# A change to a kernel

A Trainium2 kernel in raw Bass. Each change is traced through the code before it is run; then its result is given, and at the end why.

## The inputs

From the reference program:

~~~python
D_MODEL = 1024
BATCH = 1
SEQ = 2048
DEPTH = 1
DEC_BATCH = 1
DEC_SEQ = 64
PAST_LEN = 256
CHUNK = 64
N_META = 16
HEAD_DIM = 64
SWA_HEADS = 8
SWA_KV_HEADS = 2
SWA_GROUP = SWA_HEADS // SWA_KV_HEADS
WINDOW = 128
WINDOW_CHUNKS = WINDOW // CHUNK
DIFF_HEADS = 4
DIFF_V_DIM = 2 * HEAD_DIM
SWA_Q_W = SWA_HEADS * HEAD_DIM
SWA_KV_W = SWA_KV_HEADS * HEAD_DIM
DIFF_QK_W = DIFF_HEADS * 2 * HEAD_DIM
DIFF_V_W = DIFF_HEADS * DIFF_V_DIM
PROJ_W = SWA_Q_W + 2 * SWA_KV_W + 2 * DIFF_QK_W + DIFF_V_W
MIX_W = SWA_Q_W + DIFF_V_W
D_FF = -(-8 * D_MODEL // (3 * 256)) * 256
ROPE_THETA = 10000.0
NORM_EPS = 1e-6
Q_BLOCK = 128
ATTN_SCALE = HEAD_DIM ** -0.5
kernel_name = 'hymba_swa_sink_diff_attn_stream_step'
_drawn_inputs = setup_inputs
def setup_inputs(seed: int = 0) -> dict:
    key = jax.random.key(seed)
    ks = jax.random.split(key, 24)
    nrm = jax.random.normal
    f32 = jnp.float32
    swa_rows = min(WINDOW, PAST_LEN)
    return {
        'x_prompt': nrm(ks[0], (BATCH, SEQ, D_MODEL), f32),
        'x_sample': nrm(ks[1], (DEC_BATCH, DEC_SEQ, D_MODEL), f32),
        'cache_swa_k': nrm(ks[2], (DEPTH, DEC_BATCH, N_META + swa_rows, SWA_KV_HEADS, HEAD_DIM), f32),
        'cache_swa_v': nrm(ks[3], (DEPTH, DEC_BATCH, N_META + swa_rows, SWA_KV_HEADS, HEAD_DIM), f32),
        'cache_diff_k': nrm(ks[4], (DEPTH, DEC_BATCH, N_META + PAST_LEN, DIFF_HEADS, 2, HEAD_DIM), f32),
        'cache_diff_v': nrm(ks[5], (DEPTH, DEC_BATCH, N_META + PAST_LEN, DIFF_HEADS, DIFF_V_DIM), f32),
        'meta_tokens': nrm(ks[6], (N_META, D_MODEL), f32),
        'norm_mix_g': 1.0 + 0.02 * nrm(ks[7], (DEPTH, D_MODEL), f32),
        'w_in': nrm(ks[8], (DEPTH, D_MODEL, PROJ_W), f32) * D_MODEL ** -0.5,
        'attn_sinks': 0.5 * nrm(ks[9], (DEPTH, SWA_HEADS), f32),
        'lambda_q1': 0.1 * nrm(ks[10], (DEPTH, HEAD_DIM), f32),
        'lambda_k1': 0.1 * nrm(ks[11], (DEPTH, HEAD_DIM), f32),
        'lambda_q2': 0.1 * nrm(ks[12], (DEPTH, HEAD_DIM), f32),
        'lambda_k2': 0.1 * nrm(ks[13], (DEPTH, HEAD_DIM), f32),
        'subln_g': 1.0 + 0.02 * nrm(ks[14], (DEPTH, DIFF_V_DIM), f32),
        'w_out': nrm(ks[15], (DEPTH, MIX_W, D_MODEL), f32) * MIX_W ** -0.5,
        'norm_ffn_g': 1.0 + 0.02 * nrm(ks[16], (DEPTH, D_MODEL), f32),
        'w_gate': nrm(ks[17], (DEPTH, D_MODEL, D_FF), f32) * D_MODEL ** -0.5,
        'w_up': nrm(ks[18], (DEPTH, D_MODEL, D_FF), f32) * D_MODEL ** -0.5,
        'w_down': nrm(ks[19], (DEPTH, D_FF, D_MODEL), f32) * D_FF ** -0.5,
        'final_norm_g': 1.0 + 0.02 * nrm(ks[20], (D_MODEL,), f32),
    }
def setup_inputs(seed=0):
    import zlib
    import numpy as np
    out = dict(_drawn_inputs(seed))
    spreads = {}
    factors = {'attn_sinks': 26.12,
     'lambda_q1': 8.0,
     'subln_g': 5.259,
     'norm_ffn_g': 4.312,
     'final_norm_g': 8.667}
    for name, (base, spread) in spreads.items():
        noise = np.random.default_rng([zlib.crc32(name.encode()), seed]).standard_normal(out[name].shape)
        drawn = base * np.exp(spread * noise) if base else spread * noise
        out[name] = __import__('jax').numpy.asarray(drawn.astype(out[name].dtype))
    for name, factor in factors.items():
        out[name] = (out[name] * factor).astype(out[name].dtype)
    return out
~~~

## The kernel

This version passes the check below. Parts that the changes do not touch are left out, as marked.

~~~python
import math
from contextlib import ExitStack
import numpy as np
import concourse.bass as bass
from concourse import mybir
f32 = mybir.dt.float32
f16 = mybir.dt.float16
bf16 = mybir.dt.bfloat16
i32 = mybir.dt.int32
ACT = mybir.ActivationFunctionType
ALU = mybir.AluOpType
AX = mybir.AxisListType
RMAX = bass.bass_isa.ReduceOp.max
P = 128
D = 1024
KC = D // P
SEQ = 2048
META = 16
DEC = 64
# ... lines 20 to 23 left out
GRP = HS // KVS
HDIF = 4
HC = 2 * HDIF
VD = 2 * HD
# ... lines 28 to 31 left out
PROJ = 2304
NT = SEQ // P
TS = NT
NTT = NT + 1
# ... lines 36 to 40 left out
NKT = NT + 4
VW = VD + 1
WCH = 1408
class Prog:
    def __init__(self, nc, dram, ctx):
        self.nc, self.dram, self.ctx, self.sems = nc, dram, ctx, []
    def sb(self, name, shape, dt, ctx=None):
        return (ctx or self.ctx).enter_context(self.nc.sbuf_tensor(name, shape, dt))
    def ps(self, name, shape, dt, ctx):
        return ctx.enter_context(self.nc.psum_tensor(name, shape, dt))
    def sem(self, name):
        self.sems.append(self.nc.alloc_semaphore(name=name))
# ... lines 53 to 96 left out
        self.bank, self.before = {}, {}
# ... lines 98 to 113 left out
def phase_project(g, KV, WHL, K1, VH, VL):
    nc, dram = g.nc, g.dram
    with ExitStack() as ctx:
# ... lines 117 to 143 left out
        W32 = KV[:, 0:2 * KC * PROJ].bitcast(f32).rearrange("p (k n) -> p k n", k=KC)
# ... lines 145 to 166 left out
        at = (3 + NKT + 8) * HC * P + HC * (HD + 2)
# ... lines 168 to 173 left out
        SP = [g.ps(f"ws_ps{n}", [P, 512], f32, ctx) for n in range(2)]
# ... lines 175 to 192 left out
        s_ok, e_ok, pl_ok, av_ok, d_step, f_step, o_out = (
# ... lines 194 to 198 left out
        w_in = [s(f"w_chunk_in{k}") for k in range(KC)]
# ... lines 200 to 209 left out
        rows = lambda j: slice(tile_at(j) * P, (tile_at(j) + 1) * P)
        z_stores = lambda j: 16 * (0 if j < 0 else 8 + 2 * j + (2 if j == NT else 0))
        INIT = 17
        with nc.Block() as block:
            @block.sync
            def _(sp):
                def load_x(j):
                    if j:
                        sp.wait_ge(lo_ok, j)
                    sp.dma_start(X[:, :], dram["x"][rows(j), :]).then_inc(x_in, 16)
                def load_cs(j):
                    if j > 1:
                        sp.wait_ge(rot_mul, 5 * (j - 1))
                    sp.dma_start(CS[j % 2][:, :], dram["cos_sin"][rows(j), :]).then_inc(cs_in[j % 2], 16)
# ... lines 224 to 242 left out
                def store_ql(j):
                    sp.wait_ge(qld_ok, j + 1)
                    sp.dma_start(g.ql[rows(j), :], QLD.rearrange("p h d -> p (h d)")).then_inc(ql_stored, 16)
                def store_q1(j):
                    sp.wait_ge(qd_out, j + 1)
                    sp.dma_start(g.q1[rows(j), :].rearrange("p (h d) -> p h d", h=HS), QO).then_inc(q1_stored, 16)
                def store_out(j, kv):
# ... lines 250 to 253 left out
                    sp.dma_start(g.mix[rows(j), c], rows_out(j)[:, c]).then_inc(ao_stored[kv], 16)
# ... lines 255 to 267 left out
                def load_cached(n, at, r):
                    for name, a, b in (("cache_diff_k", 0, HDIF), ("cache_diff_v", HDIF, 2 * HDIF)):
                        src = dram[name].rearrange("a b r h c d -> (a b r) (h c d)" if name[-1] == "k"
                                                   else "a b r h d -> (a b r) (h d)")
                        sp.dma_start(CT[0:r, a:b, :], src[at:at + r, :].rearrange("p (h e) -> p h e", e=VD)).then_inc(cache_in[n], 16)
                def load_w_out(m):
# ... lines 274 to 277 left out
                    for n in range(2):
                        r = slice((m + n) * P, (m + n + 1) * P)
                        sp.dma_start(WB[n], dram["w_out"][0, r, :].rearrange("p (a n) -> p a n", a=8)).then_inc(wo_in[n], 16)
                xv = [slice(XV_AT * HDIF * VW, (XV_AT + 3) * HDIF * VW), slice(tail, tail + 3 * HDIF * VW)]
                def store_cached():
# ... lines 283 to 285 left out
                    sp.dma_start(g.xk.rearrange("p (h n) -> p h n", h=HC), K1[:, :, XK_AT * P:(XK_AT + 3) * P]).then_inc(x_stored, 16)
                    for n, V in enumerate((VH, VL)):
                        sp.dma_start(g.xv[n], V[:, xv[0]]).then_inc(x_stored, 16)
                def load_sample_q():
                    sp.dma_start(Q1D[0][:, :, 0:P], g.q1[rows(0), :].rearrange("p (h n) -> p h n", n=P)).then_inc(g.q_in[0], 16)
                    sp.dma_start(QLDF[0][:, 0, :, 0:HD], g.ql[rows(0), :].rearrange("p (h d) -> p h d", d=HD)).then_inc(g.ql_in[0], 16)
                def load_sample():
                    sp.wait_ge(z_ok, 6 * NTT)
                    sp.wait_ge(x_stored, 48)
                    sp.dma_start(K1C, g.xk.rearrange("p (h n) -> p h n", h=HC)).then_inc(g.kc_in, 16)
                    load_sample_q()
                    sp.dma_start(K2D[0:HD, :, NTT * P:NKT * P], g.xk.rearrange("p (h n) -> p h n", h=HC)[0:HD, :, :]).then_inc(g.k2_in[0], 16)
                    sp.wait_ge(kt_out, NT)
                    sp.dma_start(K2D[0:HD, :, NT * P:NTT * P], K1[0:HD, :, NT * P:NTT * P]).then_inc(g.k2_in[0], 16)
                    sp.dma_start(K2D[HD:HD + 2, :, :].rearrange("p h n -> p (h n)").rearrange("p (m n) -> p m n", n=P),
                                 CM[:, :].unsqueeze(1).broadcast_to([2, HC * NKT, P])).then_inc(g.k2_in[0], 16)
# ... lines 302 to 311 left out
                for k in range(KC):
                    sp.dma_start(W32[:, k, :], dram["w_in"][0, k * P:(k + 1) * P, :]).then_inc(w_in[k], 16)
# ... lines 314 to 409 left out
            def _(dve):
# ... lines 411 to 494 left out
                def keys_max_out(j):
                    dve.wait_ge(kw_out, j + 2)
                    if j > 2:
                        dve.wait_ge(s_ok, 4 * (j - 3) + 4)
# ... lines 499 to 584 left out
                def weight_max():
                    for k in range(KC):
                        dve.wait_ge(w_in[k], 16)
# ... lines 588 to 704 left out
            def _(act):
                def squares(j):
# ... lines 707 to 709 left out
                    nc.scalar.activation(NH.bitcast(bf16), X[:, :], ACT.Square, scale=D ** -0.5, accum_out=ST[:, 0:1]).then_inc(stat_ok, 1)
# ... lines 711 to 765 left out
                def keys_out(j):
                    act.wait_ge(kwt_ok, j + 1)
                    if j > 2:
                        act.wait_ge(s_ok, 4 * (j - 3) + 4)
# ... lines 770 to 775 left out
                    elif j < NT:
                        if j > 1:
                            act.wait_ge(s_ok, 4 * (j - 2) + 4)
# ... lines 779 to 782 left out
                def wqT_out(j):
                    act.wait_ge(qwt_ok, j + 1)
                    if j > 1:
                        act.wait_ge(s_ok, 4 * (j - 2) + 4)
# ... lines 787 to 802 left out
                def q2T_out(j):
                    act.wait_ge(q2t_ok, j + 1)
                    if j:
                        act.wait_ge(s_ok, 4 * (j - 1) + 4)
# ... lines 807 to 811 left out
                def exps(j, u):
                    S = SP[u % 2][:, :].rearrange("p (h n) -> p h n", h=GRP)
                    act.wait_ge(s_ok, 4 * j + u + 1)
# ... lines 815 to 833 left out
                def weight_hi(n):
                    for k in range(KC):
                        c = slice(384 * n, 384 * (n + 1))
                        nc.scalar.activation(WH[:, k, c], W32[:, k, c], ACT.Copy, scale=GM[:, k:k + 1]).then_inc(wh_ok, 1)
# ... lines 838 to 905 left out
            def _(pe):
# ... lines 907 to 973 left out
                def scores(j, u):
# ... lines 975 to 982 left out
                    nc.tensor.matmul(SP[u % 2][:, :], KW2[j % WRING][:, kv, c], Q2[:, h, :], start=False, stop=True).then_inc(s_ok, 1)
# ... lines 984 to 1072 left out
                    if now:
                        product(j, 5)
                    if one and now:
                        q2T(j - 1)
                keep_busy(64)
LAG = 3
# ... lines 1079 to 1084 stand in the diff
META_LO = slice(META_ROWS - META, META_ROWS)
class Unit:
    def __init__(self, k, g, c, kind, blocks, rows, parts, cols, buf):
        self.k, self.g, self.c, self.kind, self.blocks, self.rows, self.parts, self.cols, self.buf = (
            k, g, c, kind, blocks, rows, parts, cols, buf)
class Group:
    def __init__(self, index, stage, n, h):
        self.index, self.stage, self.n, self.h = index, stage, n, h
# ... lines 1093 to 1132 left out
class DiffPlan:
    def __init__(self):
        order = [NT // 4] + list(range(NT // 4))
        self.groups = [Group(4 * s + h, s, n, h) for s, n in enumerate(order) for h in range(HDIF)]
        self.units, self.first, self.last = [], [], {}
# ... lines 1138 to 1140 left out
        for gr in self.groups:
            self.first.append(len(self.units))
            for c in range(2):
                fulls = 0
                every = slice(0, P)
                for kind, blocks, rows, parts, cols in unit_shapes(gr):
# ... lines 1147 to 1152 left out
                    self.units.append(Unit(k, gr, c, kind, blocks, rows, parts, cols, buf))
# ... lines 1154 to 1156 left out
                    pool = wide and fulls % 4 in POOL_FULL or gr.frame and rows == every and len(blocks) > 1
# ... lines 1158 to 1163 left out
        self.first.append(self.K)
        self.stage_first = [self.first[4 * s] for s in range(len(order))] + [self.K]
        self.pieces = [list(max_pieces(gr)) for gr in self.groups]
        self.place_pieces()
    def place_pieces(self):
# ... lines 1169 to 1177 left out
        self.at = [[] for _ in range(self.K)]
        done, i = 0.0, 0
        target = 0.0
        for k in range(self.K):
            slope = 0.0
            for g in range(1, len(self.groups)):
                end = self.first[g] - 6
                if end >= k and self.release(self.groups[g].stage) <= end:
                    slope = max(slope, (cum[g - 1] - done) / (T[end + 1] - T[k]))
            target = max(target, done) + slope * w[k]
            while i < len(todo):
                p = todo[i]
                must = self.first[p.g.index] - 6 <= k
                if not must and (done + p.cost / 2 > target or self.release(p.g.stage) > k):
                    break
                self.at[k].append(p)
# ... lines 1194 to 1210 left out
        for k in range(self.K):
            for p in self.at[k]:
# ... lines 1213 to 1215 left out
            if k + 4 in self.first[1:-1]:
                transposes(self.first.index(k + 4))
        for g in self.pieces:
            g[-1].group_end = max(p.no for p in g)
    def release(self, stage):
        return 0 if stage < 2 else self.stage_first[stage - 1] + 4
    def starts(self, k):
        return self.first.index(k) if k in self.first[1:-1] else None
def phase_differential(g, WHL, K1, VH, VL):
    nc, dram = g.nc, g.dram
    plan = DiffPlan()
    units, groups, K = plan.units, plan.groups, plan.K
    with ExitStack() as ctx:
        K1C, K2, Q1, QL = diff_views(WHL)
        Q2 = [g.sb(f"dqT_lo_max{n}", [HD + 2, 2, 4 * P], f16, ctx) for n in range(2)]
# ... lines 1231 to 1234 left out
        PH = {b: g.sb(f"dp_hi_{b[0]}{b[1]}", [P, w], f16, ctx) for b, w in widths.items()}
        PL = {b: g.sb(f"dp_lo_{b[0]}{b[1]}", [P, w], f16, ctx) for b, w in widths.items() if b[0] != "meta"}
        K1M = g.sb("meta_k_copies", [P, HC, META_ROWS], f16, ctx)
        K2M = g.sb("meta_k2_copies", [HD + 2, HC, META_ROWS], f16, ctx)
        VM = g.sb("meta_v_stack", [META_ROWS, HDIF * VW], f16, ctx)
# ... lines 1240 to 1250 left out
        SP = [g.ps(f"ds_ps{n}", [P, 512], f32, ctx) for n in range(2)]
# ... lines 1252 to 1255 left out
        (zero_ok, t2_ok, q2_out, mx_ok, red_ok, m_ok, m_step, s_ok, e_ok, pl_ok, pool_lo_ok, av_ok, r_step, o_out,
# ... lines 1257 to 1263 left out
        keys1 = lambda hc, at, n: K1C[:, hc, at - NTT * P:at - NTT * P + n] if at >= NTT * P else K1[:, hc, at:at + n]
        vt = lambda V, t, h, rows: V[rows, (t * HDIF + h) * VW:(t * HDIF + h + 1) * VW]
        n_stages = len(plan.stage_first) - 1
        q_loads = lambda stage: 16 * sum(groups[4 * x].nq for x in range(stage + 1) if (x - stage) % 2 == 0)
        ratio_at = {plan.last[gr.index, c] + LAG + 1: (gr, c) for gr in groups for c in range(2)}
        square_sum_at = {plan.last[gr.index, 1] + LAG + 3: gr for gr in groups}
        scale_at = {plan.last[gr.index, 1] + LAG + 5: gr for gr in groups}
        END = K + LAG + 6
        with nc.Block() as block:
            @block.sync
            def _(sp):
                def load_q1(stage):
                    gr = groups[4 * stage]
                    for q in range(gr.nq):
                        r = (gr.tile0 + q) * P
                        sp.dma_start(Q1[stage % 2][:, :, q * P:(q + 1) * P],
                                     g.q1[r:r + P, :].rearrange("p (h n) -> p h n", n=P)).then_inc(q_in[stage % 2], 16)
                def load_ql(stage):
                    gr = groups[4 * stage]
                    for q in range(gr.nq):
                        r = (gr.tile0 + q) * P
                        sp.dma_start(QL[stage % 2][:, q, :, 0:HD], g.ql[r:r + P, :].rearrange("p (h d) -> p h d", d=HD))\
                            .then_inc(ql_in[stage % 2], 16)
# ... lines 1287 to 1290 left out
                meta_v = slice(TS * HDIF * VW, (TS + 1) * HDIF * VW)
# ... lines 1292 to 1299 left out
                for stage in range(n_stages):
                    for h in range(HDIF):
                        if h == HDIF - 1 and stage + 2 < n_stages:
                            sp.wait_ge(s_ok, plan.stage_first[stage + 1])
                            load_q1(stage + 2)
                            sp.wait_ge(t2_ok, 4 * stage + 4)
                            if stage == 0:
# ... lines 1307 to 1312 stand in the diff
            @block.gpsimd
            def _(pool):
                nc.gpsimd.memset(VM[:, :], 0.0).then_inc(vm_zero, 1)
                nc.gpsimd.memset(CO[:, 1:2], EPS).then_inc(const_ok, 1)
                nc.gpsimd.tensor_tensor(CO[:, 2:3], col(S_A), col(S_A), ALU.mult).then_inc(const_ok, 1)
                pool.wait_ge(const_ok, 2)
                nc.gpsimd.tensor_tensor(CO[:, 0:1], CO[:, 2:3], CO[:, 1:2], ALU.mult).then_inc(const_ok, 1)
                pool.wait_ge(zero_ok, 5)
                def p_lo(u):
                    pool.wait_ge(e_ok, u.k + 1)
                    r = u.rows
# ... lines 1324 to 1338 left out
                for k in range(END):
                    if k < K and plan.by_pool[k]:
# ... lines 1341 to 1346 left out
            def _(dve):
# ... lines 1348 to 1352 left out
                def reduce_piece(p):
                    dve.wait_ge(mx_ok, p.no + 1)
                    for rows, (a, b), q, n, slot in p.outs:
                        out = MP_[rows, p.g.index % AHEAD, q:q + n, p.c, slot:slot + 1]
                        if n == 1:
                            last = nc.vector.tensor_reduce(out[:, 0, :], MB[p.bank][rows, a:b], AX.X, ALU.max)
                        else:
                            w = META + CH
                            last = nc.vector.tensor_reduce(
                                out, MB[p.bank][rows, 0:n * w].rearrange("p (q n) -> p q n", n=w)[:, :, a:b], AX.X, ALU.max)
                    last.then_inc(red_ok, 1)
                def maxima(gr):
                    q, hc, Q = slice(0, gr.nq), slice(2 * gr.h, 2 * gr.h + 2), QL[gr.stage % 2]
                    M = MX[gr.index % 2]
                    dve.wait_ge(red_ok, plan.pieces[gr.index][-1].group_end + 1)
# ... lines 1368 to 1370 left out
                    if gr.stage > 1:
                        dve.wait_ge(t2_ok, 4 * gr.stage - 4)
# ... lines 1373 to 1379 left out
                def p_lo(u):
                    dve.wait_ge(e_ok, u.k + 1)
                    r = u.rows
# ... lines 1383 to 1385 left out
                def ratio(gr, c):
                    x = gr.index % 2
                    per, banks = min(2, gr.nq), (gr.nq + 1) // 2
                    dve.wait_ge(av_ok, plan.last[gr.index, c] + 1)
                    O = OP[c][:, 0:banks, 0:per * VW].rearrange("p b (q e) -> p b q e", q=per)
                    R = [RD[:, n, 0:gr.nq].rearrange("p (b q) -> p b q", b=banks) for n in range(3)]
                    wide = [P, banks, per, VD]
                    nc.vector.reciprocal(R[c].unsqueeze(3), O[:, :, :, VD:VW]).then_inc(r_step, 1)
# ... lines 1394 to 1454 left out
            def _(act):
                def q2T_out(gr):
                    act.wait_ge(t2_ok, gr.index + 1)
                    if gr.index > 1:
                        act.wait_ge(s_ok, plan.first[gr.index - 1])
                    src = MB[plan.q2_bank[gr.index]][0:HD + 2, 0:gr.nq * P].bitcast(f16).rearrange("p (c n) -> p c n", c=2)
                    nc.scalar.activation(Q2[gr.index % 2][:, :, 0:gr.nq * P], src, ACT.Copy).then_inc(q2_out, 1)
                def exps(u):
                    act.wait_ge(s_ok, u.k + 1)
                    if plan.prev[u.k] is not None:
                        act.wait_ge(av_ok, plan.prev[u.k] + 1)
# ... lines 1466 to 1471 left out
                def copy_meta_keys(out, src):
                    meta = src[:, :, TS * P + DEC:TS * P + DEC + META].unsqueeze(2)
                    nc.scalar.activation(out[:, :, :].rearrange("p h (r n) -> p h r n", n=META),
                                         meta.broadcast_to([out.shape[0], HC, META_COPIES, META]), ACT.Copy).then_inc(km_ok, 1)
# ... lines 1476 to 1486 left out
            def _(pe):
# ... lines 1488 to 1498 left out
                def q2T(gr):
                    pe.wait_ge(m_ok, gr.index + 1)
                    pe.wait_ge(ql_in[gr.stage % 2], q_loads(gr.stage))
# ... lines 1502 to 1508 left out
                def scores(u):
# ... lines 1510 to 1514 left out
                    if u.k in plan.stage_first:
                        stage = plan.stage_first.index(u.k)
                        if stage < 3:
                            pe.wait_ge(k2_in[stage], (48, 16, 16)[stage])
                    hc = 2 * gr.h + u.c
                    if u.kind == "meta":
                        pe.wait_ge(km_ok, 2)
                        out = SP[u.k % 2][0:META_ROWS, :]
                        nc.tensor.matmul(out, K1M[:, hc, :], Q1[gr.stage % 2][:, hc, :], start=True, stop=False)
                        nc.tensor.matmul(out, K2M[:, hc, :], Q2[gr.index % 2][:, u.c, :], start=False, stop=True).then_inc(s_ok, 1)
                        return
                    for t, at, q, n in u.blocks:
                        out = SP[u.k % 2][:, at:at + n * P]
                        nc.tensor.matmul(out, keys1(hc, t * P, P), Q1[gr.stage % 2][:, hc, q * P:(q + n) * P],
# ... lines 1529 to 1531 left out
                    last.then_inc(s_ok, 1)
                def values(u):
                    pe.wait_ge(pool_lo_ok if plan.by_pool[u.k] else pl_ok, plan.lo_count[u.k])
# ... lines 1535 to 1537 left out
                    first = u.k == plan.first[gr.index] or u.k - 1 == plan.last[gr.index, 0]
                    if first and gr.index:
                        pe.wait_ge(o_out, 2 * gr.index - 1 + u.c)
                    r = u.rows
                    if u.kind == "meta":
                        pe.wait_ge(vm_in, 48)
                        for q in range(gr.nq):
                            last = nc.tensor.matmul(OP[u.c][:, q // 2, (q % 2) * VW:(q % 2 + 1) * VW],
                                                    PH[u.buf][0:META_ROWS, q * P:(q + 1) * P], VM[:, gr.h * VW:(gr.h + 1) * VW],
# ... lines 1547 to 1549 left out
                    for t, at, q0, n in u.blocks:
                        for q in range(q0, q0 + n):
                            out = OP[u.c][:, q // 2, (q % 2) * VW:(q % 2 + 1) * VW]
                            ph, pl = (B[u.buf][r, at + (q - q0) * P:at + (q - q0 + 1) * P] for B in (PH, PL))
                            lead = first and q % 2 == 0
                            nc.tensor.matmul(out, ph, vt(VH, t, gr.h, r), start=lead, stop=False, skip_group_check=True)
                            nc.tensor.matmul(out, ph, vt(VL, t, gr.h, r), start=False, stop=False, skip_group_check=True)
                            last = nc.tensor.matmul(out, pl, vt(VH, t, gr.h, r), start=False,
                                                    stop=u.k == plan.last[gr.index, u.c], skip_group_check=True)
# ... lines 1559 to 1561 left out
                for p in plan.pieces[0]:
# ... lines 1563 to 1567 left out
                for k in range(K + LAG):
                    if k + 2 < K:
                        scores(units[k + 2])
                    for p in plan.at[k] if k < K else ():
                        if p.g.stage > seen:
                            seen = p.g.stage
                            pe.wait_ge(q_in[seen % 2], q_loads(seen))
                        max_piece(p)
                    nxt = plan.starts(k + 4)
# ... lines 1577 to 1583 left out
PAIRS = FF // (2 * P)
# ... lines 1585 to 1587 left out
HALF = (4 * P, 4 * P + DEC // 2)
NC7 = 7 * KC // 2
# ... lines 1590 to 1598 left out
D_PAIRS = PAIRS - 1
# ... lines 1600 to 1603 left out
def down_slots():
    def phase(first, second):
        for tp in (0, 2):
            for q in (tp, tp + 1):
                yield first[0], first[1], q, True, first[2]
# ... lines 1609 to 1612 left out
SLOTS = down_slots()
# ... lines 1614 to 1624 left out
    return (4, 0) if q == 8 else (5 + (q - Q0) // 2, (q - Q0) % 2)
def turn_at(q, n):
    k = 2 * q + n - 5 if q < Q0 else 2 * (q - Q0) + n + 15
    if k < 0 or k == 15:
        return None
    return k // 4, k % 4
def turn_column(u):
    if u < 4:
        return u * P, P
    return (4 * P, DEC // 2) if u == 4 else ((u - 5) * P, P)
def phase_output_ffn(g, U, H, N):
    nc, dram = g.nc, g.dram
    with ExitStack() as ctx:
# ... lines 1638 to 1644 stand in the diff
        SH, SL = (at16(48128, D), at16(29696, D)), (at16(49152, D), at16(30720, D))
        mt = lambda at: [at16(at + 1024 * n, KC * P).rearrange("p (k n) -> p k n", k=KC) for n in range(2)]
        MT = ((mt(50176), mt(52224)), (mt(31744), mt(33792)))
        NF = (at32(23552, D), at32(25600, D))
        NHL = ((at16(4096, 3584), at16(7680, 3584)), (at16(37888, 3584), at16(41472, 3584)))
        TC = (at32(11264, 2048), at32(45056, 2048))
        SQJ = (at16(27648, D).bitcast(bf16), at16(53504, D).bitcast(bf16))
        GN, GB = at32(51456, D), at32(54528, D)
        slot = lambda s_, h: at16(SLOT_AT[s_] + 1024 * h, 1024).rearrange("p (a n) -> p a n", a=8)
        F = at32(15360, 4096).rearrange("p (c w k n) -> p c w k n", c=2, w=2, k=4)
        quad = lambda r, c: F[:, c, :, :, r * P:(r + 1) * P].rearrange("p w k n -> p (w k) n")
        XS = [at32(29696 + 2048 * n, 1024).rearrange("p (a n) -> p a n", a=8) for n in range(3)]
        XS.append(at32(49408, 1024).rearrange("p (a n) -> p a n", a=8))
        S_OPS = (quad(0, 0), quad(0, 1), XS[1], XS[3], XS[0], quad(1, 1), XS[2])
        DW = [at32(23552 + 2048 * f, D) for f in range(2)]
        DH, DL = (at16(at, 2 * D).rearrange("p (f n) -> p f n", f=2) for at in (27648, 35840))
        AH, AL = (at16(at, 2176).rearrange("p (f n) -> p f n", f=2) for at in (37888, 40064))
        A1 = lambda i, h, o, c, w: at16(14336 + 7424 * (i % 2) + 3712 * h + 512 * o + c, w)
        A1S = lambda i, h: at16(14336 + 7424 * (i % 2) + 3712 * h + 3584, DEC * 2).rearrange("p (f n) -> p f n", f=2)
        DH1, DL1 = (at16(at, 2 * D).rearrange("p (f n) -> p f n", f=2) for at in (37888, 39936))
        WT = [at16(41984 + 1024 * k, 1024).rearrange("p (h n) -> p h n", h=2) for k in range(4)]
        TX, TY, TZ = (at32(53504 + 1024 * n, 512) for n in range(3))
        T_OF = (TY, TX, TZ, TX)
        def temp(n, k, w):
            if n < PAIRS:
                return at32(42240 + 1024 * k, w)
            if (n - PAIRS) % 2 == 0:
                return at32(29696 + 576 * k, w)
            return at32((46080 + 576 * k) if k < 9 else (36032 + 576 * (k - 9)), w)
        SI = lambda n, w: temp(n, 0, w)
        P1 = lambda n, x, w: temp(n, 1 + x, w)
        U2 = lambda n, x, w: temp(n, 3 + x, w)
        U3 = lambda n, x, w: temp(n, 5 + x, w)
        SUM = lambda n, k, w: temp(n, 7 + k, w)
        NV = [[N[:, h * NC7 * HALF[e]:(h + 1) * NC7 * HALF[e]].rearrange("p (c n) -> p c n", c=NC7) for h in range(2)]
              for e in range(2)]
        ST = g.sb("h_stats", [P, 8], f32, ctx)
        FS = g.sb("final_stats", [P, 3, NTT], f32, ctx)
        PS = g.sb("pair_scales", [P, PAIRS, 6], f32, ctx)
        GX = g.sb("gain_scale", [P, 2], f32, ctx)
        ML = g.sb("pair_max", [P, 4], f32, ctx)
        ME = g.sb("pair_max_all", [P, 4], f32, ctx)
        FE = g.sb("pair_fields", [P, 12], f32, ctx)
        FI = g.sb("pair_fields_int", [P, 6], i32, ctx)
        BK = [g.ps(f"bank{n}", [P, 512], f32, ctx) for n in range(8)]
        TM = [BK[4 + n][:, :].bitcast(f16) for n in range(2)]
        TN = [BK[6 + n][:, :].bitcast(f16) for n in range(2)]
        YO = [[BK[2 * n + m] for m in range(2)] for n in range(2)]
        SC = g.SC
        col = lambda c: SC[:, c:c + 1]
        ps = lambda i, c: PS[:, i, c:c + 1]
        s = lambda n: g.sem("o_" + n)
        m_in, wo_hi, wo_lo, gb_in, wo_st, wo_back, rows_moved = (
            s(n) for n in ("mix_in", "w_out_hi", "w_out_lo", "gain_in", "w_out_stored", "w_out_back", "rows_moved"))
        x_in = [s(f"x_in{n}") for n in range(9)]
        w_in = [s(f"w_out_in{k}") for k in range(KC)]
# ... lines 1701 to 1713 left out
        tw_ok, th_ok, tl_ok, s_ok, sh_ok, sl_ok, sah_ok, sal_ok, cv_ok = (
# ... lines 1715 to 1725 left out
        hrow = lambda t: H[:, hs(t) * D:(hs(t) + 1) * D]
# ... lines 1727 to 1748 left out
        with nc.Block() as block:
            @block.sync
            def _(sp):
                def load_mix(q):
                    if q:
                        sp.wait_ge(ml_ok, q)
                    if q == Q0:
                        sp.wait_ge(yo_ok, 2 * Q0)
                    t = ORDER[q]
                    sp.dma_start(M[og(q)], g.mix[t * P:(t + 1) * P, :]).then_inc(m_in, 16)
                def load_rows(q):
# ... lines 1760 to 1765 stand in the diff
                        sp.wait_ge(ws_ok, 4 * i - 1 + c)
                        sp.wait_ge(gw_lo, 7 * (i - 1) + (1, 6)[c])
                    for w in range(2):
                        sp.dma_start(F[:, c, w, :, :], src[w][:, 4 * c:4 * c + 4, i * 2 * P:(i + 1) * 2 * P]).then_inc(gu_in[c], 16)
                def load_down(i):
                    if i:
# ... lines 1772 to 1775 left out
                def store_slot(i, j):
                    sp.wait_ge(gw_lo, 7 * i + j + 1)
                    sp.dma_start(g.gw[i, j], at16(SLOT_AT[j], 2048)).then_inc(gw_st[j], 16)
# ... lines 1779 to 1782 left out
                def slot_back(i, j):
# ... lines 1784 to 1790 left out
                    sp.dma_start(at16(SLOT_AT[j], 2048), g.gw[i, j]).then_inc(gw_back[j], 16)
# ... lines 1792 to 1810 left out
                    sp.dma_start(dst, down_rows[r:r + P, half[h]]).then_inc(q_in[n], 16)
                def store_y(n, t):
                    sp.wait_ge(n_ok, n + 1)
                    if t < NT:
                        sp.dma_start(dram["y_prompt"][t * P:(t + 1) * P, :], hrow(t)).then_inc(stored[hs(t)], 16)
                    else:
                        sp.dma_start(dram["y_sample"], hrow(t)[0:DEC, :]).then_inc(stored[hs(t)], 16)
# ... lines 1818 to 1824 stand in the diff
                        sp.dma_start(GB, g.gain_row.broadcast_to([P, D])).then_inc(gb_in, 16)
                    if q == 3:
                        load_gate_up(0, 0)
                        load_gate_up(0, 1)
                sp.wait_ge(wo_lo, KC)
                for h, V in enumerate((WO, WOL)):
# ... lines 1831 to 1841 left out
                sp.dma_start(GN, dram["final_norm_g"].broadcast_to([P, D])).then_inc(g_in, 16)
# ... lines 1843 to 1888 left out
                for i in range(1, PAIRS):
                    more, sums = i + 1 < PAIRS, i < D_PAIRS
                    for n in range(3) if sums else ():
# ... lines 1892 to 1895 left out
                    for j in range(1, 7) if more else ():
                        if j == 4 and sums:
# ... lines 1898 to 1904 left out
            def _(pool):
# ... lines 1906 to 1964 left out
                def act_sum(n, k):
                    a11, a12, a22, a21 = (v[:, 0:256] for v in (SI(n, 256), P1(n, 0, 256), U3(n, 0, 256), U2(n, 0, 256)))
                    sums = [SUM(n, j, 256) for j in range(4)]
# ... lines 1968 to 1971 left out
                    if k > 1:
                        pool.wait_ge(s_ok, 4 * (n - PAIRS) + (None, None, 1, 3)[k])
                    nc.gpsimd.tensor_tensor(sums[k], left, right, how).then_inc(s_ok, 1)
# ... lines 1975 to 2011 left out
            def _(dve):
# ... lines 2013 to 2059 left out
                def turned_lo(u, b):
# ... lines 2061 to 2065 left out
                    nc.vector.tensor_copy(NV[e][1][:, k, c:c + w], v[:, 0:k.stop - k.start, 0:w]).then_inc(n_lo, 1)
# ... lines 2067 to 2093 left out
                def gate_up_scales(i):
# ... lines 2095 to 2104 left out
                    nc.vector.tensor_scalar(PS[:, i, 0:4].bitcast(i32), FI[:, 0:4], 23, None, ALU.arith_shift_left).then_inc(gu_sc, 1)
                def down_scales(i):
# ... lines 2107 to 2114 left out
                    nc.vector.tensor_scalar(PS[:, i, 4:6].bitcast(i32), FI[:, 4:6], 23, None, ALU.arith_shift_left).then_inc(d_sc, 1)
# ... lines 2116 to 2177 left out
                def add(e, i, y):
                    t = tiles(e)[y // 2]
                    rows = P if t < NT else DEC
# ... lines 2181 to 2184 left out
                def add_slot(i, n):
# ... lines 2186 to 2188 left out
                    if SLOTS[n] is None:
                        rows, out = DEC, hrow(TS)[0:DEC, half[n - SAMPLE]]
                    else:
                        rows, out = P, basis_region(SLOTS[n][2], SLOTS[n][4])
# ... lines 2193 to 2199 left out
                def out_weight_lo(k):
                    dve.wait_ge(wo_hi, k + 1)
                    nc.vector.scalar_tensor_tensor(WOL[0][:, k, :], W32[:, k, :], out_weight(k), WO[0][:, k, :],
                                                   ALU.mult, ALU.subtract).then_inc(wo_lo, 1)
# ... lines 2204 to 2429 left out
            def _(act):
# ... lines 2431 to 2444 left out
                def squares_out(q):
# ... lines 2446 to 2448 left out
                    nc.scalar.activation(SQJ[og(q)], hrow(ORDER[q]), ACT.Square, scale=D ** -0.5,
# ... lines 2450 to 2465 left out
                def turned_hi(u, b):
                    act.wait_ge(tn_ok, 4 * u + b + 1)
                    if u == 0 and b == 0:
                        act.wait_ge(wo_lo, KC)
                    e = 0 if u < 4 else 1
                    c, w = turn_column(u)
                    k = slice(8 * b, min(8 * b + 8, NC7))
                    v = TN[0].rearrange("p (k n) -> p k n", k=KC)
                    nc.scalar.activation(NV[e][0][:, k, c:c + w], v[:, 0:k.stop - k.start, 0:w], ACT.Copy).then_inc(n_hi, 1)
                def slot_hi(i, j):
# ... lines 2476 to 2484 left out
                    elif j > 1:
# ... lines 2486 to 2535 left out
                def act_sum_hi(i, b, n, k):
                    act.wait_ge(s_ok, 4 * (n - PAIRS) + k + 1)
                    nc.scalar.activation(A1(i, 0, S_ORDER[k], 256 * b, 256), SUM(n, k, 256), ACT.Copy).then_inc(sh_ok, 1)
                def row_squares(n):
                    e = 0 if n < 8 else 1
                    act.wait_ge(h_ok, y_base(e, PAIRS - 1) + 2 * (n - 8 * e) + 2)
                    if n == 0:
                        act.wait_ge(gu_ok, STEPS * PAIRS)
                    else:
# ... lines 2545 to 2551 stand in the diff
                    if q < last_q:
                        mix_hi(q + 1)
                    if q == Q0:
                        row_hi(4, 0)
                        row_hi(4, 1)
                    elif q:
# ... lines 2558 to 2687 left out
            def _(pe):
# ... lines 2689 to 2750 left out
                def gate_up(e, i, b, n, j, x):
# ... lines 2752 to 2762 left out
                    at, w = blocks(e)[b]
                    out = BK[PSUM_OF[j] + 3 * x][:, 0:w]
                    first = j in (0, 2, 3)
# ... lines 2766 to 2801 left out
                def down_slot(i, s_):
# ... lines 2803 to 2828 left out
                    o, w, tp, first, _ = SLOTS[s_]
                    ah, al = (A1(i, h, o, tp * P, P) for h in range(2))
                    wh, wl = (down_weight(w, h) for h in range(2))
                    nc.tensor.matmul(out[:, :], ah, wh, start=first, stop=False, skip_group_check=True)
# ... lines 2833 to 2837 left out
                def first_product():
                    pe.wait_ge(mt_hi, 1)
                    pe.wait_ge(mt_lo, 1)
                    for k in range(KC):
                        pe.wait_ge(wo_lo, k + 1)
# ... lines 2843 to 2906 left out
def build(nc, dram):
    g = Prog(nc, dram, ExitStack())
    with g.ctx:
        g.SC = g.sb("scales", [P, NSC], f32)
        g.AI4 = g.sb("inverse_scale4", [P, 4], f32)
        g.ident = g.sb("identity", [P, P], f16)
        g.q1 = nc.dram_tensor("qT_scratch", (NTT * P, HC * P), f16).ap()
        g.ql = nc.dram_tensor("q_lo_scratch", (NTT * P, HC * HD), f16).ap()
        g.xk = nc.dram_tensor("cached_kT_scratch", (P, HC * 3 * P), f16).ap()
        g.xv = [nc.dram_tensor(f"cached_v_scratch{n}", (P, 3 * HDIF * VW), f16).ap() for n in range(2)]
        g.mix = nc.dram_tensor("mix_scratch", (NTT * P, D), f32).ap()
        g.gain_row = nc.dram_tensor("gain_ffn_row", (1, D), f32).ap()
        g.wo = nc.dram_tensor("w_out_halves_scratch", (2, P, KC * D), f16).ap()
        g.gw = nc.dram_tensor("gate_up_scratch", (PAIRS, 7, P, 2048), f16).ap()
        g.wd = nc.dram_tensor("down_scratch", (PAIRS, 2, P, 2 * D), f16).ap()
        g.GF, g.SO = g.sb("gain_ffn", [P, KC], f32), g.sb("gain_sub_scaled", [P, 1], f32)
        g.SG, g.MO = g.sb("gain_sub", [P, 1], f32), g.sb("w_out_max", [P, 8 * KC], f32)
        g.MA, g.ME = (g.sb(f"w_out_{n}", [P, 2], f32) for n in ("max_parts", "max_everywhere"))
# ... lines 2925 to 2930 stand in the diff
            g.q_in, g.ql_in = ([nc.alloc_semaphore(name=f"carry_{m}{n}") for n in range(2)] for m in ("q1_in", "ql_in"))
            g.k2_in = [nc.alloc_semaphore(name=f"carry_k2_in{n}") for n in range(3)]
            g.ao_stored = [nc.alloc_semaphore(name=f"carry_ao_stored{n}") for n in range(KVS)]
            g.kc_in, g.v_in = (nc.alloc_semaphore(name=f"carry_{m}") for m in ("cached_kT_in", "cached_v_in"))
            phase_project(g, KV, WHL, K1, VH, VL)
            g.phase_end()
            g.sems += g.q_in + g.ql_in + g.k2_in + g.ao_stored + [g.kc_in, g.v_in]
            phase_differential(g, WHL, K1, VH, VL)
        H = g.sb("residual_rows", [P, 9 * D], f32)
        N = g.sb("ffn_inT_sums", [P, 2 * NC7 * HALF[1]], f16)
        U = g.sb("tail_buffers", [P, 56576], f16)
        phase_output_ffn(g, U, H, N)
_OUT = [("y_prompt", (SEQ, D), (1, SEQ, D)), ("y_sample", (DEC, D), (1, DEC, D)),
        ("p_swa_k", (META + WIN, KVS * HD), (1, 1, META + WIN, KVS, HD)),
        ("p_swa_v", (META + WIN, KVS * HD), (1, 1, META + WIN, KVS, HD)),
        ("p_diff_k", (META + SEQ, HC * HD), (1, 1, META + SEQ, HDIF, 2, HD)),
        ("p_diff_v", (META + SEQ, HDIF * VD), (1, 1, META + SEQ, HDIF, VD)),
        ("s_swa_k", (META + WIN, KVS * HD), (1, 1, META + WIN, KVS, HD)),
        ("s_swa_v", (META + WIN, KVS * HD), (1, 1, META + WIN, KVS, HD)),
        ("s_diff_k", (DEC, HC * HD), (1, 1, DEC, HDIF, 2, HD)),
        ("s_diff_v", (DEC, HDIF * VD), (1, 1, DEC, HDIF, VD))]
def _tables():
# ... lines 2953 to 2960 left out
def kernel(**inputs):
# ... lines 2962 to 2964 left out
    rows = [a["x_prompt"][0], a["x_sample"][0], a["meta_tokens"],
            np.zeros((NTT * P - SEQ - DEC - META, D), np.float32)]
    arrays = {"x": np.concatenate(rows, axis=0), "cos_sin": _tables(), "ident": np.eye(P, dtype=np.float16),
              "lambdas": np.stack([a[n] for n in ("lambda_q1", "lambda_k1", "lambda_q2", "lambda_k2")], axis=1)}
    for n in ("cache_swa_k", "cache_swa_v", "cache_diff_k", "cache_diff_v", "w_in", "attn_sinks",
              "w_out", "w_gate", "w_up", "w_down"):
# ... lines 2971 to 2975 left out
    dram = {n: nc.dram_tensor(f"in_{n}", v.shape, mybir.dt.from_np(v.dtype), kind="ExternalInput").ap()
            for n, v in arrays.items()}
    for n, shape, _ in _OUT:
        dram[n] = nc.dram_tensor(f"out_{n}", shape, f32, kind="ExternalOutput").ap()
# ... lines 2980 to 2982 left out
~~~

## The check

Each version is built for the chip and then run in the instruction-level simulator with its race detector on. The run must end, and the outputs must be finite and agree with the reference within bounds. A version can fail by a data race, a semaphore race, a deadlock, NaN or inf, wrong values, a read of memory that it has not written, or a refusal by the build. The simulator fills memory that was never written with NaN and refuses most reads of bytes that still belong to an earlier tile.

## Change 1, to the kernel above

~~~diff
--- before.py
+++ after.py
@@ -1079,6 +1079,7 @@
 RING = 5
 NPIECE_SLOTS = 6
 AHEAD = 8
+EARLY = 6
 POOL_FULL = (0, 1, 2)
 META_COPIES = 5
 META_ROWS = META_COPIES * META
@@ -1307,6 +1308,11 @@
                                 for kv in range(KVS):
                                     sp.wait_ge(g.ao_stored[kv], 16 * NTT)
                             load_ql(stage + 2)
+                        if h == HDIF - 1 and stage + 1 == n_stages:
+                            sp.wait_ge(s_ok, plan.first[4 * stage + h])
+                            for k in range(EARLY):
+                                sp.dma_start(g.KV[:, 2 * k * D:2 * (k + 1) * D].bitcast(f32),
+                                             dram["w_out"][0, k * P:(k + 1) * P, :]).then_inc(g.w_early, 16)
                         store(groups[4 * stage + h])
                 for x in range(2):
                     sp.wait_ge(stored[x], 16 * len(groups) // 2)
@@ -1638,7 +1644,7 @@
         half = slice(0, D // 2), slice(D // 2, D)
         at16 = lambda at, n: U[:, at:at + n]
         at32 = lambda at, n: U[:, at:at + 2 * n].bitcast(f32)
-        W32 = N[:, 0:2 * KC * D].bitcast(f32).rearrange("p (k n) -> p k n", k=KC)
+        W32 = H[:, 0:KC * D].rearrange("p (k n) -> p k n", k=KC)
         wout = lambda at: at16(at, KC * D).rearrange("p (k n) -> p k n", k=KC)
         WO, WOL = (wout(29696), wout(15360)), (wout(37888), wout(4096))
         M = (at32(46080, D), at32(49408, D))
@@ -1760,6 +1766,8 @@
                     t = ORDER[q]
                     if q >= Q0:
                         sp.wait_ge(stored[hs(t)], 16)
+                    elif t < KC:
+                        sp.wait_ge(wo_lo, t + 1)
                     sp.dma_start(hrow(t), dram["x"][t * P:(t + 1) * P, :]).then_inc(x_in[hs(t)], 16)
                 def load_gate_up(i, c):
                     if i:
@@ -1818,7 +1826,7 @@
                 for q in range(Q0):
                     load_mix(q)
                     if q == 0:
-                        for k in range(KC):
+                        for k in range(EARLY, KC):
                             sp.dma_start(W32[:, k, :], dram["w_out"][0, k * P:(k + 1) * P, :]).then_inc(w_in[k], 16)
                     load_rows(q)
                     if q == 0:
@@ -2545,7 +2553,10 @@
                         act.wait_ge(sq_ok, n)
                     nc.scalar.activation(SQJ[1], hrow(n), ACT.Square, scale=D ** -0.5, accum_out=FS[:, 0, n:n + 1]).then_inc(sq_ok, 1)
                 def out_weight_hi(k):
-                    act.wait_ge(w_in[k], 16)
+                    if k < EARLY:
+                        act.wait_ge(g.w_early, 16 * EARLY)
+                    else:
+                        act.wait_ge(w_in[k], 16)
                     nc.scalar.activation(WO[0][:, k, :], W32[:, k, :], ACT.Copy, scale=out_weight(k)).then_inc(wo_hi, 1)
                 def output_tile(q):
                     last_q = Q0 - 1 if q < Q0 else NTT - 1
@@ -2925,6 +2936,7 @@
         with ExitStack() as att:
             nk, nv = HC * NTT * P, NKT * HDIF * VW
             KV = g.sb("keys_values", [P, nk + 2 * nv], f16, att)
+            g.KV, g.w_early = KV, nc.alloc_semaphore(name="carry_w_out_early")
             K1 = KV[:, 0:nk].rearrange("p (h n) -> p h n", h=HC)
             VH, VL = KV[:, nk:nk + nv], KV[:, nk + nv:nk + 2 * nv]
             WHL = g.sb("w_in_hi_lo", [P, 2 * KC * PROJ], f16, att)
~~~

### Trace

1. The hunks, in order.
- `EARLY = 6` is a new constant.
- The SP program of the differential phase gains a wait on `s_ok` and six DMAs into `g.KV`, each adding 16 to `g.w_early`.
- `W32` moves from the front of `N` to `H[:, 0:KC * D]`.
- `load_rows` gains `sp.wait_ge(wo_lo, t + 1)` for `t < KC` when q < Q0.
- The `w_out` loads of the last phase shrink to chunks 6 and 7.
- `out_weight_hi` waits on `g.w_early` for chunks 0 to 5.
- `build` stores `g.KV` and allocates one semaphore outside `g.sems`.

2. Do the early bytes land where `W32` reads? The DMA for k writes f16 columns 2048k to 2048(k+1), which are bytes 4096k to 4096(k+1) of `KV`. `W32[:, k, :]` is f32 columns 1024k to 1024(k+1) of `H`, which are bytes 4096k to 4096(k+1) of `H`. `KV` is the first tensor entered in `att`. `H` is the first entered after `att` closes, and every tensor before `att` is still alive. With allocation in stack order both start at the same address. The allocator itself is not printed; this is the main assumption. `H` is 36864 bytes and `N` starts behind it, so the early 24576 bytes stay inside `H`.

3. Which live data of phase two is overwritten? `nk` is 8 * 17 * 128 = 17408 f16 columns, and the DMAs cover columns 0 to 12287, all inside `K1`. One head component takes 17 * 128 = 2176 columns. Components 0 to 4 end at 10880, and component 5 spans 10880 to 13055. Components 6 and 7 start at 13056, above 12287. `VH` and `VL` start at 17408. Only hc 0 to 5 are lost.

4. Does the wait cover the readers of hc 0 to 5? There are five stages of four heads. The branch fires at stage 4, h = 3, so it waits for `plan.first[19]`. Each unit adds one to `s_ok` on its last matmul, so that value means units 0 to `first[19]-1` have finished their scores. The Trainium skill, on TensorE, says matmuls complete in program order. The remaining units have `hc = 2 * gr.h + u.c` = 6 or 7, so `keys1` reads outside the overwritten columns.

5. Could a maximum piece still read hc 0 to 5? A piece of group g is forced out once `self.first[p.g.index] - 6 <= k`. The score of unit `first[19]-1` is issued at k = `first[19]-3`. Pieces of groups up to 18 are placed at or before `first[18]-6`, which is earlier on the same PE queue. Pieces of group 19 belong to h = 3. The read side holds there too.

6. Other readers of `K1` include `copy_meta_keys` on ACT and the copies into K2. The ACT copies add to `km_ok`. PE waits `km_ok` for 2 before any meta unit, and thus before it gives the SP its `s_ok` value. The copy `K2D[0:HD, ...]` from `K1` adds to `k2_in[0]`, and PE waits 48 there. Stages 1 and 2 wait 16 each on the other two. All of these precede `first[19]`. The phase-one store of `K1` to `g.xk` adds to `x_stored`, and SP waits 48 before it loads from `g.xk`. Lines 1563 to 1567 and 1577 to 1583 of the PE program are left out; any dummy matmul there cannot be judged.

7. Can the SP stall? Before the new wait it issued `store(groups[18])`, whose outputs come from units already past their scores. PE needs nothing from the SP's last store in order to issue the scores of group 18 or earlier. The new wait is therefore met, and `store(groups[19])` follows.

8. The semaphore `g.w_early`: six DMAs of 16 give 96, and ACT waits for `16 * EARLY` = 96. Only the full total is awaited, so shared increments from DMAs in flight do not mislead; the skill's DMA page warns about partial counts, and no partial count is used here. The semaphore is not in `g.sems`, so the clears that go through that list leave it alone while the loads may still be in flight. There is one user before and one after.

9. Does anything write the early bytes before ACT reads them? In the last phase `H` is written by `load_rows`. For q = 0 with t = 0 it waits `wo_lo` for 1; for t = 5 it waits for 6; for t = 7, for 8. `out_weight_lo(k)` waits `wo_hi` for k + 1 and then reads `W32[:, k, :]`, so `wo_lo` at t + 1 covers both the ACT and the DVE reader of chunk t. This needs `hs(t)` = t for t < 8. The definition is left out, but nine slots, `x_in` with nine entries and `hrow(n)` fit it. The sample tile, at t = 16, takes slot 8, beyond the eight chunks. Later tiles wait `stored[hs(t)]`, far after `wo_lo` is complete.

10. Is there a cycle from the new wait in `load_rows`? On the SP the order at q = 0 is `load_mix(0)`, chunks 6 and 7, then `load_rows(0)`. All eight chunks are thus already issued when the SP first waits on `wo_lo`. `out_weight_hi` itself waits only for the weights, and `wo_lo` needs `wo_hi`. At q = 1, `load_mix(1)` waits `ml_ok` 1, which comes from the mix tile already loaded. `load_rows(1)` waits `wo_lo` 5. The gain row `GB` now leaves after `wo_lo` 1; it is the FFN gain, which weight splitting has no visible reason to need. PE's `first_product` waits for `mt_hi`, `mt_lo` and `wo_lo`, none of which depends on x rows. No cycle appears, though some ACT and DVE order is left out.

11. Does anything depend on the old place in `N`? `turned_hi` still waits `wo_lo` for KC before its first write of `NV`; this is now merely redundant. The sums in `N` no longer share bytes with `W32`. `w_in[0]` to `w_in[5]` are no longer incremented, and the only printed waiter, `out_weight_hi`, no longer waits on them.

12. Legality: each DMA moves a [128, 1024] f32 block from DRAM to a 4-byte aligned f32 view of SBUF, with no cast. ACT and DVE read f32 from SBUF as before. One more semaphore is taken and no SBUF is added.

13. Weighing: the riskiest new access is the early write over `K1` while the last group is still being scored. It is closed by `sp.wait_ge(s_ok, plan.first[4 * stage + h])` together with 12288 < 13056. The second is x rows over `W32`, closed by `sp.wait_ge(wo_lo, t + 1)`. What remains is the common base address of `KV` and `H` and the unprinted `hs`. The forecast is that the version passes; if it failed, a race or stale weights through those two points would be the likeliest form.

Verdict before the run: it passes the check (chance of passing: 82 in 100).

### Result

The version read memory that it had not written, or went out of bounds.

~~~text
RuntimeError: Attempt to read data for sbuf tensor residual_rows (id: 121) accessed memory that's potentially conflicting with
  - keys_values (line 48, 
~~~

## Trying a fix

The message names a read through `residual_rows` (id 121) of bytes that `keys_values` still holds; its line 48 is the allocation inside `sb`. The new DMAs write `w_out` chunks 0 to 5 through `g.KV`, bytes 0 to 24575. After `att` closes, `H` is another tensor, and `out_weight_hi` reads those chunks through `W32` on `H`. No write through `H` stands between. Step 2 matched addresses but not ownership: the early DMA line and the moved `W32` set the fault off together. One tensor must own the bytes from load to read. Keeping only `KV` alive beside `N` and `U` costs 250176 bytes. `H` plus `U` is 75008 f16 columns, while `KV` plus `WHL` is 38048 + 36864 = 74912, so one lasting tensor can serve both pairs.

~~~diff
--- before.py
+++ after.py
@@ -2936,9 +2936,10 @@
         with ExitStack() as att:
             nk, nv = HC * NTT * P, NKT * HDIF * VW
-            KV = g.sb("keys_values", [P, nk + 2 * nv], f16, att)
+            BIG = g.sb("shared_buffers", [P, 18 * D + 56576], f16)
+            KV = BIG[:, 0:nk + 2 * nv]
             g.KV, g.w_early = KV, nc.alloc_semaphore(name="carry_w_out_early")
             K1 = KV[:, 0:nk].rearrange("p (h n) -> p h n", h=HC)
             VH, VL = KV[:, nk:nk + nv], KV[:, nk + nv:nk + 2 * nv]
-            WHL = g.sb("w_in_hi_lo", [P, 2 * KC * PROJ], f16, att)
+            WHL = BIG[:, nk + 2 * nv:nk + 2 * nv + 2 * KC * PROJ]
             g.q_in, g.ql_in = ([nc.alloc_semaphore(name=f"carry_{m}{n}") for n in range(2)] for m in ("q1_in", "ql_in"))
             g.k2_in = [nc.alloc_semaphore(name=f"carry_k2_in{n}") for n in range(3)]
@@ -2949,7 +2950,7 @@
             g.sems += g.q_in + g.ql_in + g.k2_in + g.ao_stored + [g.kc_in, g.v_in]
             phase_differential(g, WHL, K1, VH, VL)
-        H = g.sb("residual_rows", [P, 9 * D], f32)
+        H = BIG[:, 0:18 * D].bitcast(f32)
         N = g.sb("ffn_inT_sums", [P, 2 * NC7 * HALF[1]], f16)
-        U = g.sb("tail_buffers", [P, 56576], f16)
+        U = BIG[:, 18 * D:18 * D + 56576]
         phase_output_ffn(g, U, H, N)
 _OUT = [("y_prompt", (SEQ, D), (1, SEQ, D)), ("y_sample", (DEC, D), (1, DEC, D)),
~~~

The DMA and `W32` now name the same tensor at the same columns, so no earlier tensor owns the bytes read. The last phase keeps its space total; the first two gain 96 f16 columns, 192 bytes per partition. The risks are that small growth, a left-out line that needs a tensor handle instead of a view of `KV`, `WHL`, `H` or `U`, and an ordering fault that the first stop hid. Printed uses are slices, which views allow, so a pass is likelier than not. Chance of passing: 76 in 100.

The patched version passed the check.

The pass confirms that one owning tensor for load and read removes the refusal, and that 96 more f16 columns fit in the first two phases; the patched version was not run on a chip. The number 48 stands in the printed part of the message, just before the cut. The patch removes the refusal and keeps all six early loads. If `KV` and `H` had the same base before it, the loads and reads touch the same bytes in both versions, and the patch only quiets the check; what it adds is that the shared address no longer rests on the allocator. It gives up a guard: with `BIG` over both pairs, a stale read across phases is no longer refused by ownership. The four edits were not tested apart.

## Why change 1 failed

The rule comes from the check's own text: most reads of bytes that still belong to an earlier tile are refused. Before the change, the `w_out` loads and `W32` both went through `N`. `act.wait_ge(g.w_early, 16 * EARLY)` orders time and transfers no ownership. If the two bases coincide, as the allocation order suggests, a chip would read the right weights; the failing version was not run on one.

The trace in hindsight. Step 2 went wrong. It asked only whether the addresses match: "With allocation in stack order both start at the same address." Step 9 looked for later overwrites, not for the tensor under which the bytes had been written. Step 13 named the common base as a remaining risk, but expected a race or stale weights rather than a refused read.

The printed code was enough. `KV` is entered in `att`, `H` is a new `g.sb` made after `att` closes, and `range(EARLY, KC)` leaves no DMA that writes chunks 0 to 5 under `H`. In the patched version both are slices of one tensor from column 0, so step 2's assumption about the allocator is no longer needed. The counts in steps 3, 4 and 8 (12288 below 13056, hc 6 and 7, 96) hold on recount.

To carry over. When a prefetch is carried across the end of a tensor's scope, check that the later read goes through the same allocation as the write; matching addresses and a full semaphore wait do not satisfy this checker.
